# A change to a kernel

A Trainium2 kernel in Tile. Each change is traced through the code before it is run; then its result is given, and at the end why.

## The inputs

From the reference program:

~~~python
D_MODEL = 1024
BATCH = 1
SEQ = 1024
DEPTH = 1
DEC_BATCH = 1
DEC_SEQ = 32
PAST_LEN = 1024
CHUNK = 64
N_HEADS = 8
HEAD_DIM = 64
D_ATTN = N_HEADS * HEAD_DIM
D_CONV = D_MODEL // 2
CONV_WIDTH = 31
D_FF = ((8 * D_MODEL // 3 + 255) // 256) * 256
Q_BLOCK = 128
RMS_EPS = 1e-6
LN_EPS = 1e-5
NEG = -1e30
D_IN = 2 * D_CONV + 3 * D_ATTN + N_HEADS + 2 * D_MODEL
kernel_name = "hybrid_conformer_fox_stream_step"
_drawn_inputs = setup_inputs
def setup_inputs(seed: int = 0) -> dict:
    key = jax.random.key(seed)
    ks = jax.random.split(key, 24)
    L = DEPTH
    def nrm(k, shape, scale):
        return jax.random.normal(k, shape, jnp.float32) * scale
    return {
        "x_prompt": nrm(ks[0], (BATCH, SEQ, D_MODEL), 1.0),
        "x_sample": nrm(ks[1], (DEC_BATCH, DEC_SEQ, D_MODEL), 1.0),
        "cache_k": nrm(ks[2], (L, DEC_BATCH, PAST_LEN, N_HEADS, HEAD_DIM), 1.0),
        "cache_v": nrm(ks[3], (L, DEC_BATCH, PAST_LEN, N_HEADS, HEAD_DIM), 1.0),
        "cache_logf": jax.nn.log_sigmoid(nrm(ks[4], (L, DEC_BATCH, PAST_LEN, N_HEADS), 1.0) + 3.0),
        "state_conv": nrm(ks[5], (L, DEC_BATCH, CONV_WIDTH - 1, D_CONV), 1.0),
        "norm_mix_g": 1.0 + nrm(ks[6], (L, D_MODEL), 0.02),
        "w_in": nrm(ks[7], (L, D_MODEL, D_IN), D_MODEL ** -0.5),
        "b_f": jax.random.uniform(ks[8], (L, N_HEADS), jnp.float32, 1.0, 5.0),
        "w_dw": nrm(ks[9], (L, CONV_WIDTH, D_CONV), CONV_WIDTH ** -0.5),
        "b_dw": nrm(ks[10], (L, D_CONV), 0.02),
        "ln_g": 1.0 + nrm(ks[11], (L, D_CONV), 0.02),
        "ln_b": nrm(ks[12], (L, D_CONV), 0.02),
        "w_conv_pw": nrm(ks[13], (L, D_CONV, D_MODEL), D_CONV ** -0.5),
        "w_attn_o": nrm(ks[14], (L, D_ATTN, D_MODEL), D_ATTN ** -0.5),
        "w_out": nrm(ks[15], (L, D_MODEL, D_MODEL), D_MODEL ** -0.5),
        "norm_ffn_g": 1.0 + nrm(ks[16], (L, D_MODEL), 0.02),
        "w_gate": nrm(ks[17], (L, D_MODEL, D_FF), D_MODEL ** -0.5),
        "w_up": nrm(ks[18], (L, D_MODEL, D_FF), D_MODEL ** -0.5),
        "w_down": nrm(ks[19], (L, D_FF, D_MODEL), D_FF ** -0.5),
        "final_norm_g": 1.0 + nrm(ks[20], (D_MODEL,), 0.02),
    }
def setup_inputs(seed=0):
    import zlib
    import numpy as np
    out = dict(_drawn_inputs(seed))
    spreads = {}
    factors = {'cache_logf': 3.483,
     'b_dw': 4.112,
     'ln_g': 6.708,
     'ln_b': 8.0,
     'norm_ffn_g': 4.089,
     'final_norm_g': 2.942}
    for name, (base, spread) in spreads.items():
        noise = np.random.default_rng([zlib.crc32(name.encode()), seed]).standard_normal(out[name].shape)
        drawn = base * np.exp(spread * noise) if base else spread * noise
        out[name] = __import__('jax').numpy.asarray(drawn.astype(out[name].dtype))
    for name, factor in factors.items():
        out[name] = (out[name] * factor).astype(out[name].dtype)
    return out
~~~

## The kernel

This version passes the check below. Parts that the changes do not touch are left out, as marked.

~~~python
from collections import deque
from contextlib import ExitStack
import concourse.bass as bass
import concourse.tile as tile
from concourse import mybir
from concourse.masks import make_identity
F32 = mybir.dt.float32
FR = mybir.dt.float32r
AF = mybir.ActivationFunctionType
ALU = mybir.AluOpType
PSUM = bass.MemoryType.PSUM
DRAM = bass.MemoryType.DRAM
P = 128
NP = 1024
NS = 32
T = NP + NS
NCH = 3
CH = T // NCH
TT = (128, 128, 96)
KD = 8
H = 8
DC = 512
NFF = 22
W_Q, W_K, W_V, W_F, W_GC, W_GA = 1024, 1536, 2048, 2560, 2568, 3592
HIST = 30
FF_PARTS = (4, 5, 5, 5, 3)
CW = 264
# ... lines 28 to 41 left out
SIG = 13
WARM = 20
A_SUMS = {1: ((0, 0), (1, 1), ALU.add), 2: ((1, 0), (1, 1), ALU.add), 3: ((0, 0),), 4: ((1, 1),),
          5: ((0, 0), (0, 1), ALU.add), 6: ((1, 0), (0, 0), ALU.subtract), 7: ((0, 1), (1, 1), ALU.subtract)}
B_SUMS = {1: ((0, 0), (1, 1), ALU.add), 2: ((0, 0),), 3: ((0, 1), (1, 1), ALU.subtract),
# ... lines 47 to 52 stand in the diff
class Plan:
    def __init__(self, slack):
        self.pe = self.act = self.dve = 0.0
        self.s_free, self.t_free = 0.0, [0.0, 0.0]
        self.slack = slack
# ... lines 58 to 72 left out
class Thread:
    def __init__(self, gen):
        self.gen, self.at, self.alive = gen, 0.0, True
    def run(self, now):
        if not self.alive or (self.at is not None and self.at > now):
            return False
        try:
            before = self.at
            self.at = next(self.gen)
            return not (before is None and self.at is None)
# ... lines 83 to 85 left out
class Stream:
    def __init__(self, gen, rate, tc=None, ahead=0, credit=0.0):
        self.gen, self.rate, self.credit, self.alive = gen, rate, credit, True
        self.tc, self.ahead = tc, ahead
    def step(self):
        try:
            if self.ahead:
                with self.tc.high_priority(self.ahead):
                    next(self.gen)
            else:
                next(self.gen)
        except StopIteration:
            self.alive = False
    def tick(self):
        self.credit += self.rate
        while self.alive and self.credit >= 1.0:
            self.credit -= 1.0
            self.step()
class Builder:
    def __init__(self, ctx, tc, I, O):
        self.tc, self.nc, self.I, self.O = tc, tc.nc, I, O
        pool = lambda **kw: ctx.enter_context(tc.tile_pool(**kw))
# ... lines 108 to 110 left out
        self.rawp = pool(name="raws", bufs=2, side="right")
        self.wtp = pool(name="weights", bufs=4, side="right")
        self.phase = ExitStack()
        pool = lambda **kw: self.phase.enter_context(tc.tile_pool(**kw))
        self.up = pool(name="units", bufs=N_U)
        self.cp = pool(name="chunks", bufs=N_C)
        self.pd = pool(name="psd", bufs=3, space=PSUM)
# ... lines 118 to 126 left out
    def name(self, s):
        self.n += 1
        return f"{s}{self.n}"
# ... lines 130 to 134 left out
        return self.rawp.tile([P, KD, P], F32, tag="raw", name=self.name("raw"))[:, 0:k, :]
    def w_tile(self, s, k):
        return self.wtp.tile([P, KD, P], FR, tag="w", name=self.name(s))[:, 0:k, :]
# ... lines 138 to 141 left out
    def psd(self):
        return self.pd.tile([P, 512], F32, tag="d", name=self.name("pd"))
# ... lines 144 to 178 left out
    def split(self, src, hi, lo, lo_engine=None, hi_engine=None):
        nc = self.nc
        if hi_engine is None:
            nc.scalar.copy(hi, src)
        else:
            hi_engine.tensor_copy(hi, src)
        (lo_engine or nc.gpsimd).tensor_tensor(lo, src, f32(hi), ALU.subtract)
# ... lines 186 to 204 left out
        nc.scalar.activation(a, ps, AF.Identity, bias=eps_tile, scale=scale)
        nc.scalar.activation(r, ps, AF.Ln, bias=eps_tile, scale=scale)
# ... lines 207 to 212 left out
        self.col, at = {}, 0
# ... lines 214 to 217 left out
        self.rows = {}
# ... lines 219 to 221 left out
        self.rows[nm] = self.C(s="row")[:, 0:P]
        engine.dma_start(self.rows[nm][0:n], self.I[nm].rearrange("o (k p) -> (o k) p", p=P))
    def late_loads(self):
        nc, I = self.nc, self.I
# ... lines 226 to 228 left out
        nc.sync.dma_start(self.dwr[0:31], I["w_dw"][0])
        self.st = self.U([DC], s="st")
        nc.sync.dma_start(self.st[0:HIST], I["state_conv"][0, 0])
        self.bf = self.S([P, H])
        nc.sync.dma_start(self.bf, I["b_f"].to_broadcast([P, H]))
        self.wfr = self.U([KD, H], s="wfr")
        nc.sync.dma_start(self.wfr, I["w_in"][0].rearrange("(k p) n -> p k n", p=P)[:, :, W_F:W_F + H])
        self.lf = self.U([17, H], s="lf")
        nc.sync.dma_start(self.lf[:, 8:16, :], I["cache_logf"][0, 0].rearrange("(t p) h -> p t h", p=P))
    def constants(self):
        nc, I = self.nc, self.I
# ... lines 240 to 242 left out
        self.ones = self.K([P, P], "ones")
        nc.vector.memset(self.ones, 1.0)
        self.tri = self.U([P], s="tri")
        nc.gpsimd.affine_select(self.tri, self.ones, pattern=[[1, P]], compare_op=ALU.is_ge, fill=0.0, base=0,
# ... lines 247 to 254 left out
        for _ in range(WARM):
            self.transpose(t[:, 0:P], self.ident, P)
    def vectors(self, names):
        nc = self.nc
        t = self.pst()
        for nm in names:
            o, n = self.col[nm]
            self.transpose(t[:, o:o + n], self.rows.pop(nm)[0:n], n)
        o, e = self.col[names[0]][0], sum(self.col[names[-1]])
        nc.vector.tensor_copy(self.vec[:, o:e], t[:, o:e])
    def late_constants(self):
# ... lines 266 to 268 left out
        at = self.col["ln_b"][0]
        nc.vector.tensor_scalar(self.lnb2, self.vec[:, at:at + 4], 0.5, None, op0=ALU.mult)
# ... lines 271 to 282 left out
        wf = self.wf = self.U([KD, 2 * H], FR, "wf")
        nc.scalar.copy(wf[:, :, 0:H], self.wfr)
        nc.vector.tensor_tensor(wf[:, :, H:2 * H], self.wfr, f32(wf[:, :, 0:H]), ALU.subtract)
# ... lines 286 to 289 left out
    def jobs(self):
        I = self.I
        w_in = I["w_in"][0].rearrange("(k p) n -> p k n", p=P)
        L = []
        win = lambda o: L.append((w_in[:, :, o:o + P], KD))
# ... lines 295 to 299 left out
        self.early, self.late = gates[:16 - LATE], gates[16 - LATE:]
        gate = lambda s, j: win((W_GC, W_GA)[s] + P * j)
        for s, j in self.early:
            gate(s, j)
        for p in range(4):
            win(W_V + P * p)
            win(W_Q + P * p)
# ... lines 307 to 315 stand in the diff
    def w_load(self, i, unit=False):
        if i < len(self.L) and i not in self.raw:
            src, k = self.L[i]
            r = self.U([k, P], s="raw") if unit else self.raw_tile(k)
            self.nc.sync.dma_start(r, src)
            self.raw[i] = r
    def w_split(self, i, unit=False, lo_engine=None, hi_engine=None):
        if i >= len(self.L) or i in self.w:
            return
        self.w_load(i)
        k = self.L[i][1]
        if unit:
            hi, lo = self.U([k, P], FR, "whi"), self.U([k, P], FR, "wlo")
        else:
            hi, lo = self.w_tile("whi", k), self.w_tile("wlo", k)
        with self.tc.high_priority(300):
            self.split(self.raw[i], hi, lo, lo_engine or self.w_engine, hi_engine)
        self.plan.on_act(self.plan.pe, 1.0)
        self.w[i] = (hi, lo)
    def products(self, ps, w, rhs, c, ks, n=CH, cols=None):
        nc = self.nc
        hi, lo = w
        m, total = 0, 3 * len(ks)
        for k in ks:
            xh, xl = rhs(k, c)
            for a, b in ((hi, xh), (hi, xl), (lo, xh)):
                lhs = a[:, k, :] if cols is None else a[:, cols, :]
                nc.tensor.matmul(ps[:, :n], lhs, b, start=(m == 0), stop=(m == total - 1))
                m += 1
                if m % 4 == 0:
                    self.tick()
    def dense(self, rhs, evac, unit_next=False):
        i = self.at
        self.at += 1
# ... lines 350 to 353 left out
        for c in range(NCH):
            ps = self.psd()
            self.products(ps, self.w[i], rhs, c, range(self.L[i][1]))
            evac(c, ps[:, :CH])
        del self.w[i], self.raw[i]
    def dense_group(self, n, rhs, evacs, before=lambda c: None):
        i0 = self.at
        self.at += n
        ks = range(self.L[i0][1])
# ... lines 363 to 366 left out
        for c in range(NCH):
            before(c)
            for i in range(i0, i0 + n):
                ps = self.psd()
                self.products(ps, self.w[i], rhs, c, ks)
                evacs[i - i0](c, ps[:, :CH])
        for i in range(i0, i0 + n):
            del self.w[i], self.raw[i]
    def load_x(self, c, after=lambda r: None):
        nc, I = self.nc, self.I
        tiles = []
        for r, n in enumerate(TT):
            t0 = CH * c + P * r
            x = self.U([NP], s="x")
            e = min(t0 + n, NP)
            nc.sync.dma_start(x[0:e - t0], I["x_prompt"][0, t0:e])
            if e < t0 + n:
                nc.sync.dma_start(x[e - t0:n], I["x_sample"][0])
            tiles.append(x)
            after(r)
        return tiles
    def x_stats(self, c, xs):
# ... lines 389 to 391 left out
        for r, n in enumerate(TT):
            junk = self.U([NP], s="junk")
# ... lines 394 to 423 left out
    def x_feature(self, c, k, xs):
# ... lines 425 to 427 left out
        raw = self.C(s="xT")
# ... lines 429 to 435 left out
        hi, lo = self.C(FR, "xh"), self.C(FR, "xl")
# ... lines 437 to 440 left out
    def x_scaled(self, c, k, xs, t):
# ... lines 442 to 445 left out
        hi, lo = self.C(FR, "xh"), self.C(FR, "xl")
        g = self.g("norm_mix_g", k)
        nc.scalar.activation(hi, t, AF.Copy, scale=g)
        raw = self.C(s="xT")
        nc.scalar.copy(raw, t)
        nc.vector.scalar_tensor_tensor(lo, raw, g, f32(hi), op0=ALU.mult, op1=ALU.subtract)
        self.xn[k, c] = (hi, lo)
        nc.sync.dma_start(self.xT[k, :, CH * c:CH * c + CH], raw)
    def first_products(self, xs):
        nc = self.nc
        stats = self.stats = {c: self.x_stats(c, xs[c]) for c in range(NCH)}
        ps = [self.psd(), self.psd()]
        features = {}
        def products(i, k):
            hi, lo = self.w[i]
            xh, xl = self.xn[k, 0]
            for m, (a, b) in enumerate(((hi, xh), (lo, xh), (hi, xl))):
                nc.tensor.matmul(ps[i][:, :CH], a[:, k, :], b, start=(k + m == 0), stop=(k == 7 and m == 2))
        def step(c, n=1):
# ... lines 465 to 569 left out
    def prep(self, c, xs):
        for _ in self.stats[c]:
            yield
        todo = [self.x_feature(c, k, xs) for k in range(KD)]
        for k in range(KD + 3):
            for i in (k, k - 1, k - 2, k - 3):
                if 0 <= i < KD:
                    next(todo[i], None)
            if c == 1 and k in (0, 1, 3, 6):
                next(self.stats[2])
            yield
    def glu(self, t, c, ps, is_gate, scale=None):
# ... lines 582 to 611 left out
        for src, dst in ((lambda t: self.cut[:, t, :], self.O["conv_prompt"]),
                         (lambda t: self.cus[:, t, NS:], self.O["conv_sample"])):
# ... lines 614 to 620 left out
    def sample_conv(self):
        nc = self.nc
        acc = self.accs = self.C(s="accs")[:, 0:P].rearrange("p (t n) -> p t n", n=NS)
        for t in range(4):
            x = self.U([31, NS], s="taps")
            at = self.cus[:, t, :]
# ... lines 627 to 631 left out
    def conv(self):
        nc = self.nc
        for t in range(4):
            while not self.cu_done.get(t):
                yield
            acc = self.acc[t] = self.U([T], s="acc")
# ... lines 638 to 651 left out
    def norm_conv(self):
        nc, acc, plan = self.nc, self.acc, self.plan
        self.acc = None
        cs = lambda c: slice(CH * c, CH * c + CH)
# ... lines 656 to 665 left out
        for c in range(NCH):
            yield max(plan.ready(e), plan.t_next())
            ps, at = summed(a, c)
# ... lines 669 to 682 left out
        for c in range(NCH):
            yield max(plan.ready(e), plan.t_next())
            ps, at = summed(a, c)
# ... lines 686 to 722 left out
    def forget_products(self):
        nc, I = self.nc, self.I
# ... lines 725 to 737 left out
    def forget(self):
# ... lines 739 to 745 left out
        ws = self.U([9, 16 + 4 * H], s="ws")
# ... lines 747 to 760 left out
        s2 = a
# ... lines 762 to 771 left out
        for _ in range(3):
# ... lines 773 to 801 left out
    def evac_v(self, p, c, ps):
# ... lines 803 to 811 left out
        def part(s):
# ... lines 813 to 817 left out
            for hh in range(2):
                src = vt[:, ts, 64 * hh:64 * hh + 64]
# ... lines 820 to 830 left out
    def evac_k(self, p, c, ps):
# ... lines 832 to 837 left out
        cs = slice(CH * c, CH * c + n)
# ... lines 839 to 869 left out
        hi, lo = self.C(FR, "qh"), self.C(FR, "ql")
        nc.scalar.activation(hi, ps, AF.Copy, scale=-0.125)
# ... lines 872 to 878 left out
    def q_load(self, p, hh, half):
        q = self.U([2, 512], FR, "q")
        src = self.qd[p, :, 64 * hh:64 * hh + 64, 512 * half:512 * half + 512].rearrange("a p n -> p a n")
# ... lines 882 to 884 left out
    def attention(self):
# ... lines 886 to 889 left out
        def prep(n):
            p, hh, g = items[n]
            h = 2 * p + hh
            if g == 0:
                ckb[p, hh] = self.U([NP], s="ckb")
                nc.sync.dma_start(ckb[p, hh], self.cT[0, h:h + 1, 0:NP].to_broadcast([P, NP]))
            if g % 2 == 0:
                qt[p, hh, g // 2] = self.q_load(p, hh, g // 2)
# ... lines 898 to 906 left out
        def scores(n, b):
# ... lines 908 to 919 left out
            mx, z = self.S([P, 1]), self.S([P, 1])
# ... lines 921 to 1032 left out
    def sample_attention(self, u):
        nc, I = self.nc, self.I
        cols = slice(256 * u, 256 * u + 256)
# ... lines 1036 to 1070 left out
        s2 = self.pst()
        for i in range(2):
# ... lines 1073 to 1077 left out
            nc.tensor.matmul(s2[r, 0:NS], q, self.ksf[:, 2 * u + i, :], start=True, stop=True)
        m1, m2, z = self.S([P, 1]), self.S([P, 1]), self.S([P, 1])
        nc.vector.tensor_tensor_reduce(l[:, 0:NP], s, l[:, 0:NP], 1.0, 3e38, ALU.add, ALU.min, m1)
        nc.vector.tensor_tensor_reduce(l[:, NP:T], s2[:, 0:NS], l[:, NP:T], 1.0, m1, ALU.add, ALU.min, m2)
# ... lines 1082 to 1098 left out
        self.transpose(t[0:NS, 0:P], l[:, NP:T], P)
# ... lines 1100 to 1102 left out
        for i in range(2):
# ... lines 1104 to 1106 left out
            r = slice(64 * i, 64 * i + 64)
# ... lines 1108 to 1110 left out
            for hh in range(2):
                b = slice(64 * hh, 64 * hh + 64)
                nc.vector.tensor_copy(self.os[b, p, :], o[b, 32 * hh:32 * hh + 32])
# ... lines 1114 to 1119 left out
    def gates(self, blocks):
        nc = self.nc
        for s, j in blocks:
            def evac(c, ps):
                x = self.C(s="gate")
                if (s, j) in self.late:
                    nc.scalar.copy(x, ps)
                else:
                    nc.scalar.activation(x, ps, AF.Sigmoid)
                nc.sync.dma_start(self.gd[s, j, :, CH * c:CH * c + CH], x)
                if (s, j) == self.late[-3] and c < 2:
# ... lines 1131 to 1133 left out
                if (s, j) == self.late[-1]:
                    self.conv_operand(c)
            self.dense(self.rx, evac)
    def gate_load(self, s, j, c):
        x = self.C(s="gate")
        self.nc.sync.dma_start(x, self.gd[s, j, :, CH * c:CH * c + CH])
        return x
    def conv_operand(self, c):
        nc = self.nc
        for k in range(KD):
            del self.xn[k, c]
        for t in range(4):
            self.cc[t, c] = self.C(FR, "cch"), self.C(FR, "ccl")
            for i, x in enumerate(self.cc[t, c]):
                nc.sync.dma_start(f32(x), self.ccd[t, i, :, CH * c:CH * c + CH])
    def mixers(self, region):
        nc = self.nc
        rc = lambda k, c: self.cc[k, c]
        loaded = self.loaded
        def gated(j):
            for i in (j, j + 1):
                if i < 8 and i not in loaded:
                    loaded[i] = [self.gate_load(0, i, c) for c in range(NCH)]
# ... lines 1157 to 1163 stand in the diff
            self.dense(rc, gated(j))
        self.cc.clear()
        self.drain_threads()
        region.close()
    def pools(self):
        self.phase.close()
        self.phase = ExitStack()
        return lambda **kw: self.phase.enter_context(self.tc.tile_pool(reuse_waits="tile", **kw))
    def tokens_in_pairs(self):
        pool = self.pools()
        self.pa, self.pb = pool(name="first", bufs=N_A), pool(name="second", bufs=N_B)
        self.tp = pool(name="passing", bufs=N_D)
        self.wx = pool(name="weights2", bufs=N_WX)
        self.rawx = pool(name="raws2", bufs=2)
        self.sums = pool(name="sums", bufs=2)
        self.pd = pool(name="psd2", bufs=7, space=PSUM)
        self.pt = pool(name="pst2", bufs=1, space=PSUM)
# ... lines 1181 to 1188 stand in the diff
        return pool.tile([P, 4, CW], dt, tag="q", name=self.name(s))
    def D(self, s="d"):
        return self.tp.tile([P, 2, CW], F32, tag="d", name=self.name(s))
    def start_queue(self, queue, slots):
        self.queue, self.slots, self.raws, self.taken, self.begun = queue, slots, {}, 0, 0
    def fetch(self, ahead):
        while self.begun < min(self.taken + ahead, len(self.queue)):
            i, src = self.begun, self.queue[self.begun]
            k = src.shape[1]
            r = self.raw_in_turn(i % self.slots, k)
            self.nc.sync.dma_start(r, src)
            self.raws[i] = r
            self.begun += 1
    def raw_in_turn(self, i, k):
        if i < 2:
            return self.raw_tile(k)
        return self.rawx.tile([P, KD, P], F32, tag="raw", name=self.name("rawx"))[:, 0:k, :]
    def take(self):
        self.fetch(1)
        r = self.raws.pop(self.taken)
        self.taken += 1
        return r
    def block(self, lo_engine=None):
        r = self.take()
        k = r.shape[1]
        if k <= 4:
            t = self.w_tile("whl", KD)
            hi, lo = t[:, 0:k, :], t[:, 4:4 + k, :]
        else:
            hi, lo = self.w_tile("whi", k), self.w_tile("wlo", k)
        with self.tc.high_priority(150):
            self.split(r, hi, lo, lo_engine)
        return hi, lo
    def block_products(self, ps, w, rhs, n):
        hi, lo = w
        m, total = 0, 3 * hi.shape[1]
        for k in range(hi.shape[1]):
            xh, xl = rhs(k)
            for a, b in ((hi, xh), (hi, xl), (lo, xh)):
                self.nc.tensor.matmul(ps[:, :n], a[:, k, :], b, start=(m == 0), stop=(m == total - 1))
                m += 1
# ... lines 1230 to 1274 stand in the diff
        nc = self.nc
        xts = []
        work = None
        self.z = [{}, {}]
        def xt_load(p, j):
            xts.append(self.D("xt"))
            o = 2 * CW * p
            nc.sync.dma_start(xts[-1].rearrange("p c n -> p (c n)"), self.xT[j, :, o:o + 2 * CW])
        order = [(p, j) for p in range(2) for j in range(8)]
        xt_load(0, 0)
        first = [self.Q(self.pa, s="raw").rearrange("p c n -> p (c n)")[:, 0:NP].rearrange("p (k n) -> p k n", n=P)
# ... lines 1286 to 1292 stand in the diff
            self.fetch(3)
            if n + 1 < len(order):
                xt_load(*order[n + 1])
            wj, xt = w, xts.pop(0)
            w = self.block(nc.vector) if n + 1 < len(order) else None
            sq = self.D("sq")
            for c in range(2):
                if j % 4 == 0:
                    h[j // 4, c] = self.Q((self.pa, self.pb)[p], s="h")
                ps = self.psd()
                self.block_products(ps, wj, lambda k: (x[:, 2 * (k % 2) + c, :] for x in self.mx[p, k // 2]), CW)
                x = h[j // 4, c][:, j % 4, :]
                nc.vector.tensor_add(x, ps[:, :CW], xt[:, c, :])
                o = CW * (2 * p + c)
                nc.sync.dma_start(self.hd[j, :, o:o + CW], x)
                nc.scalar.activation(sq[:, c, :], x, AF.Square)
                if work:
                    next(work, None)
            if acc is None:
                acc = sq
# ... lines 1313 to 1335 stand in the diff
        nc.scalar.activation(r, r, AF.Exp, scale=-0.5)
        nc.vector.scalar_tensor_tensor(a, a, -0.5, r, op0=ALU.mult, op1=ALU.mult)
        nc.vector.tensor_mul(a, a, r)
        nc.vector.scalar_tensor_tensor(r, a, 1.5, r, op0=ALU.add, op1=ALU.mult)
# ... lines 1340 to 1343 left out
        for i in order:
            terms = B_SUMS[i]
            for q in terms[:2]:
                if q not in normed:
                    normed.add(q)
# ... lines 1349 to 1355 left out
            x = h[terms[0]]
            if len(terms) > 1:
                x = self.Q(self.pb, s="sum")
                nc.vector.tensor_tensor(x, h[terms[0]], h[terms[1]], terms[2])
            for q in terms[:2]:
# ... lines 1361 to 1363 left out
            pool = (self.pa, self.pb)[p]
            self.z[p][i] = self.Q(pool, FR, "zh"), self.Q(pool, FR, "zl")
            self.split(x, *self.z[p][i], nc.vector)
            x = None
# ... lines 1368 to 1420 stand in the diff
            r = self.raw_in_turn(2 * self.turn + i, KD)
            self.nc.sync.dma_start(r, src)
            out.append(r)
        self.turn = 1 - self.turn
        return out
    def ffn_up(self):
        nc = self.nc
        order = list(range(NFF)) + [0]
# ... lines 1429 to 1465 stand in the diff
        self.up = pool(name="units2", bufs=34)
        self.pd = pool(name="psd3", bufs=4, space=PSUM)
        self.pS = pool(name="pss3", bufs=1, space=PSUM)
        self.pt = pool(name="pst3", bufs=2, space=PSUM)
        wd = self.I["w_down"][0].rearrange("(k p) n -> p k n", p=P)
        queue, f0 = [], 1
        for nf in FF_PARTS[:-1]:
            queue += [wd[:, f0:f0 + nf, P * j:P * j + P] for j in range(8)]
            f0 += nf
        queue += [wd[:, f:f + 1, :].rearrange("p o (k n) -> p (o k) n", n=P) for f in (*range(f0, NFF), 0)]
        self.start_queue(queue, 2)
        self.h = []
        f0 = 1
        self.fetch(2)
        w = self.block()
        def hidden(f0, nf):
            out = [(self.U([T], FR, "hh"), self.U([T], FR, "hl")) for _ in range(nf)]
            xs = [self.U([T], s="hid") for _ in range(nf)]
            chunks = [slice(CH * c, CH * c + CH) for c in range(NCH)]
            for cs in chunks if f0 == 1 else (slice(0, T),):
                for f, x in enumerate(xs):
                    nc.sync.dma_start(x[:, cs], self.hidd[(f0 + f) % NFF, :, cs])
            for cs in chunks:
                for x, (hi, lo) in zip(xs, out):
                    self.split(x[:, cs], hi[:, cs], lo[:, cs], nc.vector)
            return out
        hid = hidden(f0, FF_PARTS[0])
        for part, nf in enumerate(FF_PARTS):
# ... lines 1494 to 1498 left out
            for j in range(KD):
                if part == 0:
                    h = self.U([T], s="h")
                    nc.sync.dma_start(h, self.hd[j])
                    self.h.append(h)
                h, wj = self.h[j], w
                self.fetch(2)
                if j < KD - 1 or part + 2 < len(FF_PARTS):
                    w = self.block()
                if j == 4:
                    nxt = hidden(f0, FF_PARTS[part + 1])
                for c in range(NCH):
                    ps = self.psd()
                    self.block_products(ps, wj, lambda k: rh(k, c), CH)
                    s = h[:, CH * c:CH * c + CH]
                    nc.vector.tensor_add(s, ps[:, :CH], s)
            hid = nxt
    def last_part(self, nf, rh):
        nc, I = self.nc, self.I
        ws = []
        for f in range(nf):
            r = self.take()
            hi, lo = self.U([KD, P], FR, "whi"), self.U([KD, P], FR, "wlo")
            self.split(r, hi, lo)
            ws.append((hi, lo))
        self.gf = self.U([NP], s="gf")
        nc.sync.dma_start(self.gf, I["final_norm_g"].rearrange("(o n) -> o n", o=1).to_broadcast([P, NP]))
        self.npair = 0
        ht = []
        for c in range(NCH - 1):
            for j in range(KD):
                ps = self.psd()
                m = 0
                for f in range(nf):
                    xh, xl = rh(f, c)
                    hi, lo = ws[f]
# ... lines 1535 to 1541 left out
            if c == 0:
                self.streams.append(Stream(self.residual_rows(ht), ROW_RATE))
# ... lines 1544 to 1547 left out
        for r, n in enumerate(TT):
# ... lines 1549 to 1552 left out
            for s, (a, e) in enumerate(parts):
                ps = self.psd()
                cols = slice(a, e)
# ... lines 1556 to 1605 left out
    def write_rows(self, c, r, x, ss, y):
# ... lines 1607 to 1612 left out
        last, rest = ss[:n, m:m + 1], ss[:n, m - 1:m]
# ... lines 1614 to 1619 left out
        if c < NCH - 1:
            nc.vector.tensor_mul(rstd[:n], rstd[:n], q[:n])
            for s in range(2):
                cols = slice(512 * s, 512 * s + 512)
# ... lines 1624 to 1630 left out
        e = min(t0 + n, NP)
# ... lines 1632 to 1634 left out
    def build(self):
        nc = self.nc
        self.xn, self.sg, self.cu, self.cu_done, self.acc = {}, {}, {}, {}, {}
        self.vf, self.v, self.kf, self.k, self.ready = {}, {}, {}, {}, {}
        self.mx, self.z, self.cc = {}, {}, {}
        self.c_done, self.rbc, self.loaded = False, {}, {}
        self.M = {"p": mybir.EngineType.PE, "a": mybir.EngineType.Activation, "d": mybir.EngineType.DVE}
        self.w_engine = nc.gpsimd
        D = lambda shape, s: self.dram.tile(shape, F32, name=s)
        self.xT = D([KD, P, T], "xT")
        self.qd = D([4, 2, P, NP], "qd")
        self.cT = D([2, H, T], "cT")
        self.od = D([4, P, NP], "od")
        self.ccd = D([4, 2, P, T], "ccd")
        self.gd = D([2, KD, P, T], "gd")
        self.md, self.hd = D([KD, P, T], "md"), D([KD, P, T], "hd")
        self.hidd = D([NFF, P, T], "hidd")
# ... lines 1652 to 1657 left out
        with self.tc.manual_schedule(engines={mybir.EngineType.SP}):
            r0 = self.raw[0] = self.raw_tile(KD)
            half = lambda s: nc.sync.dma_start(r0[:, 4 * s:4 * s + 4, :], self.L[0][0][:, 4 * s:4 * s + 4, :])
# ... lines 1661 to 1671 left out
        self.ksf, self.os = self.K([P, 4, NS], "ksf"), self.K([P, 4, NS], "os")
        with self.tc.manual_schedule(engines=set(self.M.values())):
# ... lines 1674 to 1676 left out
        for i in range(4):
            del self.w[i], self.raw[i]
        self.at = 4
        xs.clear()
        cv = Stream(self.conv(), CONV_RATE)
        self.w_engine = nc.vector
        self.streams.append(cv)
# ... lines 1684 to 1687 left out
        region = ExitStack()
# ... lines 1689 to 1691 left out
        self.streams.append(Stream(self.forget(), FORGET_RATE))
        for p in range(4):
# ... lines 1694 to 1696 left out
            if p == 0:
# ... lines 1698 to 1700 left out
                region.close()
                region.enter_context(self.tc.manual_schedule(engines={M["p"]}))
                self.attention()
        self.task(lambda: nc.sync.dma_start(tok("v_sample"), self.vs[0:NS]))
        while self.norm.alive:
# ... lines 1706 to 1715 stand in the diff
        "final_norm_g"]
_OUTS = [("y_prompt", (1, 1024, 1024)), ("y_sample", (1, 32, 1024)), ("k_prompt", (1, 1, 1024, 8, 64)),
         ("v_prompt", (1, 1, 1024, 8, 64)), ("logf_prompt", (1, 1, 1024, 8)), ("conv_prompt", (1, 1, 30, 512)),
         ("k_sample", (1, 1, 32, 8, 64)), ("v_sample", (1, 1, 32, 8, 64)), ("logf_sample", (1, 1, 32, 8)),
         ("conv_sample", (1, 1, 30, 512))]
def kernel(**inputs):
# ... lines 1722 to 1725 left out
    arrays, I, O = {}, {}, {}
    for name in _INS:
        a = _np.ascontiguousarray(inputs[name])
        arrays[f"in_{name}"] = a
        I[name] = nc.dram_tensor(f"in_{name}", a.shape, F32, kind="ExternalInput").ap()
    for name, shape in _OUTS:
        O[name] = nc.dram_tensor(f"out_{name}", shape, F32, kind="ExternalOutput").ap()
    with tile.TileContext(nc) as tc, ExitStack() as ctx:
        Builder(ctx, tc, I, O).build()
    r = _run(nc, [arrays], core_ids=[0])
    return tuple(r.results[0][f"out_{name}"] for name, _ in _OUTS)
~~~

## The check

Each version is built for the chip and then run in the instruction-level simulator with its race detector on. The run must end, and the outputs must be finite and agree with the reference within bounds. A version can fail by a data race, a semaphore race, a deadlock, NaN or inf, wrong values, a read of memory that it has not written, or a refusal by the build. The simulator fills memory that was never written with NaN and refuses most reads of bytes that still belong to an earlier tile. Tile gives a tile its slot at its first write; tiles of one tag take their slots in the order in which the code first writes them, while other ready work may be reordered; a deadlock over slots is found when the kernel is built.

## Change 1, to the kernel above

~~~diff
--- before.py
+++ after.py
@@ -47,6 +47,9 @@
           4: ((1, 0), (0, 0), ALU.subtract), 5: ((1, 1),), 6: ((0, 0), (0, 1), ALU.add), 7: ((1, 0), (1, 1), ALU.add)}
 ORDER = (1, 5, 2, 6, 7, 3, 4)
 EARLY = (1, 5, 7, 4, 3, 2, 6)
+STEPS = {0: "s0", 1: "p0", 2: "s3", 3: "p3", 4: "s4", 5: "p4", 8: "s1", 9: "p1 s2", 10: "p2", 11: "p5", 13: "p6"}
+STEPS_0 = {0: "s0", 1: "p0 s1", 2: "p1 s2", 3: "p2 s3", 4: "p3 s4", 5: "p4 p5", 6: "p6"}
+STEPS_1 = {7: "s0", 8: "p0 s3", 9: "p3 s4", 10: "p4 s1", 11: "p1 s2", 12: "p2 p5", 13: "p6"}
 BANK = {1: "a", 5: "b", 2: "c", 6: "d", 7: "a", 3: "b", 4: "c"}
 def f32(ap):
     return ap.bitcast(F32)
@@ -307,9 +310,10 @@
             win(W_K + P * p)
         for s, j in self.late:
             gate(s, j)
-        w = I["w_conv_pw"][0].rearrange("(k p) n -> p k n", p=P)
-        for j in range(8):
-            L.append((w[:, :, P * j:P * j + P], 4))
+        for w in (I["w_conv_pw"][0], I["w_attn_o"][0]):
+            w = w.rearrange("(k p) n -> p k n", p=P)
+            for j in range(8):
+                L.append((w[:, :, P * j:P * j + P], 4))
         self.L = L
         self.raw, self.w = {}, {}
         self.at = 0
@@ -1157,7 +1161,7 @@
             x = loaded.pop(j)
             def evac(c, ps):
                 nc.vector.tensor_mul(x[c], ps, x[c])
-                nc.sync.dma_start(self.md[j, :, CH * c:CH * c + CH], x[c])
+                (nc.sync if j < 7 else nc.scalar).dma_start(self.md[j, :, CH * c:CH * c + CH], x[c])
             return evac
         self.dense_group(2, rc, (gated(0), gated(1)))
         for j in range(2, 8):
@@ -1181,8 +1185,11 @@
         I = self.I
         rows = lambda w: w.rearrange("(k p) n -> p k n", p=P)
         cols = lambda w, j: w[:, :, P * j:P * j + P]
-        self.start_queue([cols(rows(I["w_attn_o"][0]), j) for j in range(8)] +
-                         [cols(rows(I["w_out"][0]), j) for _ in range(2) for j in range(8)], 4)
+        n = len(self.L)
+        self.start_queue([x for x, _ in self.L[-8:]] + [cols(rows(I["w_out"][0]), j) for _ in range(2) for j in range(8)], 4)
+        for i in range(2):
+            self.raws[i] = self.raw.pop(n - 8 + i)
+        self.begun = 2
         wg, wu = rows(I["w_gate"][0]), rows(I["w_up"][0])
         self.units = [(cols(wg, f), cols(wu, f)) for f in range(NFF)]
     def Q(self, pool, dt=F32, s="q"):
@@ -1230,45 +1237,62 @@
     def attn_out(self):
         nc = self.nc
         late = set(self.late)
-        self.fetch(3)
-        w = self.block()
+        o = []
+        for c in range(4):
+            o.append(self.Q(self.pa, s="o"))
+            e = min(CW, NP - CW * c)
+            nc.sync.dma_start(o[c][:, :, 0:e], self.od[:, :, CW * c:CW * c + e].rearrange("a p n -> p a n"))
+        self.fetch(4)
         def loads(j):
-            out = [self.Q(self.pa, s="gate") for _ in range(2)]
+            out = [self.Q(pool, s="gate") for pool in (self.pa, self.pb if j < 3 else self.pa)]
             for x, src in zip(out, (self.gd[1, j], self.md[j])):
                 nc.sync.dma_start(x.rearrange("p c n -> p (c n)"), src)
+            if (1, j) in late:
+                nc.scalar.activation(out[0], out[0], AF.Sigmoid)
             return out
         oh = {}
+        def products(j, w, g, c):
+            ps = self.psd()
+            self.block_products(ps, w, lambda k: (oh[c][0][:, k, :], oh[c][1][:, k, :]), CW)
+            nc.vector.tensor_mul(g[:, c, :], ps[:, :CW], g[:, c, :])
+        def sums(j, g, m, p):
+            if j % 2 == 0:
+                mx[p, j // 2] = self.Q(self.pb, FR, "mh"), self.Q(self.pb, FR, "ml")
+            cs = slice(2 * p, 2 * p + 2)
+            nc.vector.tensor_add(g[:, cs, :], g[:, cs, :], m[:, cs, :])
+            b = 2 * (j % 2)
+            hi, lo = (x[:, b:b + 2, :] for x in mx[p, j // 2])
+            self.split(g[:, cs, :], hi, lo, nc.vector)
+        mx = {}
+        ws = [self.block() for _ in range(3)]
+        gm = []
         for c in range(4):
-            x = self.Q(self.pa, s="o")
-            e = min(CW, NP - CW * c)
-            with self.tc.high_priority(400):
-                nc.sync.dma_start(x[:, :, 0:e], self.od[:, :, CW * c:CW * c + e].rearrange("a p n -> p a n"))
-            if e < CW:
-                nc.vector.tensor_copy(x[:, :, e:CW], self.os)
+            x = o.pop(0)
+            if c == 3:
+                nc.vector.tensor_copy(x[:, :, NP - CW * c:CW], self.os)
             oh[c] = self.Q(self.pa, FR, "oh"), self.Q(self.pa, FR, "ol")
             self.split(x, *oh[c], nc.vector)
-        x = None
-        mx = {}
-        nxt = loads(0)
-        for j in range(8):
+            x = None
+            if c == 0:
+                gm = [loads(j) for j in range(3)]
+            for j in range(3):
+                products(j, ws[j], gm[j][0], c)
+                if c % 2:
+                    sums(j, *gm[j], c // 2)
+            if c == 2:
+                w = self.block()
+        ws, gm = None, None
+        nxt = loads(3)
+        for j in range(3, 8):
             (g, m), wj = nxt, w
             self.fetch(3)
             nxt = loads(j + 1) if j < 7 else None
             w = self.block()
-            if (1, j) in late:
-                nc.scalar.activation(g, g, AF.Sigmoid)
-            for p in range(2):
-                if j % 2 == 0:
-                    mx[p, j // 2] = self.Q(self.pb, FR, "mh"), self.Q(self.pb, FR, "ml")
-                for c in (2 * p, 2 * p + 1):
-                    ps = self.psd()
-                    self.block_products(ps, wj, lambda k: (oh[c][0][:, k, :], oh[c][1][:, k, :]), CW)
-                    nc.vector.tensor_mul(g[:, c, :], ps[:, :CW], g[:, c, :])
-                cs = slice(2 * p, 2 * p + 2)
-                nc.vector.tensor_add(g[:, cs, :], g[:, cs, :], m[:, cs, :])
-                b = 2 * (j % 2)
-                hi, lo = (x[:, b:b + 2, :] for x in mx[p, j // 2])
-                self.split(g[:, cs, :], hi, lo, nc.vector)
+            for c in range(4):
+                products(j, wj, g, c)
+                if c % 2:
+                    sums(j, g, m, c // 2)
+            g = m = None
         self.mx = mx
         return w
     def out_proj(self, w):
@@ -1286,7 +1310,7 @@
                  for _ in range(2)]
         for r, src in zip(first, self.units[0]):
             nc.sync.dma_start(r, src)
-        self.ahead = self.unit_weights(first, nc.vector, [self.wx] * 6 + [self.wtp])
+        prep = self.unit_weights(first, nc.vector, [self.wx] * 6 + [self.wtp])
         for n, (p, j) in enumerate(order):
             if j == 0:
                 h, acc = {}, None
@@ -1313,23 +1337,20 @@
             else:
                 nc.vector.tensor_add(acc, acc, sq)
             if n in (1, 2, 3, 4, 5, 6):
-                self.unit = next(self.ahead)
+                prep(f"s{n - 1} p{n - 1}")
             if j == 7:
                 for k in range(4):
                     del self.mx[p, k]
                 for _ in work or ():
                     pass
                 work = self.pair_operand(p, h, acc, (EARLY, ORDER)[p])
-        first = None
-        for self.unit in self.ahead:
-            pass
-        self.work = work
+        self.unit, self.work = prep("p6"), work
     def pair_operand(self, p, h, acc, order):
         nc = self.nc
         a, r = self.D("na"), self.D("nr")
         for c in range(2):
             t = self.pst()
-            self.tc.keep_in_program_order(nc.tensor.matmul(t[:, :CW], self.ones, acc[:, c, :], start=True, stop=True))
+            nc.tensor.matmul(t[:, :CW], self.ones, acc[:, c, :], start=True, stop=True)
             nc.scalar.activation(a[:, c, :], t[:, :CW], AF.Identity, bias=self.eps_rms, scale=1.0 / 1024)
             nc.scalar.activation(r[:, c, :], t[:, :CW], AF.Ln, bias=self.eps_rms, scale=1.0 / 1024)
         acc = None
@@ -1368,53 +1389,64 @@
             yield
     def unit_weights(self, r, lo_engine, pools):
         nc = self.nc
-        out = {}
-        for i, pool in zip(ORDER, pools):
-            terms = A_SUMS[i]
-            q = lambda t: r[t[0]][:, 4 * t[1]:4 * t[1] + 4, :]
-            src = q(terms[0])
-            if len(terms) > 1:
-                src = self.sums.tile([P, 4, P], F32, tag="s", name=self.name("ws"))
-                nc.vector.tensor_tensor(src, q(terms[0]), q(terms[1]), terms[2])
-            t = pool.tile([P, KD, P], FR, tag="w", name=self.name("whl"))
-            out[i] = t[:, 0:4, :], t[:, 4:8, :]
-            self.split(src, *out[i], lo_engine)
-            if i == ORDER[-1]:
-                r.clear()
-            yield out
-    def seven_products(self, w, z, between):
+        out, sums = {}, {}
+        def prep(steps):
+            for step in steps.split():
+                at = int(step[1])
+                i = ORDER[at]
+                terms = A_SUMS[i]
+                a = [r[b][:, 4 * h:4 * h + 4, :] for b, h in terms[:2]]
+                if step[0] == "s":
+                    if len(terms) > 1:
+                        sums[i] = self.sums.tile([P, 4, P], F32, tag="s", name=self.name("ws"))
+                        nc.vector.tensor_tensor(sums[i], a[0], a[1], terms[2])
+                else:
+                    t = pools[at].tile([P, KD, P], FR, tag="w", name=self.name("whl"))
+                    out[i] = t[:, 0:4, :], t[:, 4:8, :]
+                    self.split(sums.pop(i, a[0]), *out[i], lo_engine)
+                a = None
+                if len(out) == 7:
+                    r.clear()
+            return out
+        return prep
+    def seven_products(self, w, p, between):
         nc = self.nc
         banks = {}
-        t, s = self.D("t"), self.D("t")
+        t, s, y = self.D("t"), self.D("t"), self.D("y")
         t1, t2, t5 = t[:, 0, :], t[:, 1, :], s[:, 0, :]
+        y0, y1 = y[:, 0, :], y[:, 1, :]
         copies = {1: t1, 5: t5, 2: t2}
+        add = lambda out, a, b, op=ALU.add: nc.vector.tensor_tensor(out, a, b, op)
         for i in ORDER:
             b = BANK[i]
             first = b not in banks
             if first:
                 banks[b] = self.psd()[:, :CW]
-            last = i not in copies
             hi, lo = w[i]
-            zh, zl = z[i]
+            zh, zl = self.z[p][i]
             for k in range(4):
-                for m, (x, y) in enumerate(((hi, zh), (hi, zl), (lo, zh))):
-                    nc.tensor.matmul(banks[b], x[:, k, :], y[:, k, :], start=first and k == m == 0,
-                                     stop=last and k == 3 and m == 2, skip_group_check=True)
-            if not last:
+                for m, (x, z) in enumerate(((hi, zh), (hi, zl), (lo, zh))):
+                    nc.tensor.matmul(banks[b], x[:, k, :], z[:, k, :], start=first and k == m == 0,
+                                     stop=i not in copies and k == 3 and m == 2, skip_group_check=True)
+            between()
+            if i in copies:
                 nc.scalar.copy(copies[i], banks[b])
             if i == 2:
                 nc.gpsimd.tensor_tensor(t2, t2, t5, ALU.add)
                 nc.gpsimd.tensor_tensor(t1, t1, t2, ALU.subtract)
             if i == 6:
-                nc.vector.tensor_tensor(t1, banks["d"], t1, ALU.add)
+                add(t1, banks["d"], t1)
             if i == 7:
-                nc.vector.tensor_tensor(t2, banks["a"], t2, ALU.subtract)
+                add(t2, banks["a"], t2, ALU.subtract)
             if i == 3:
-                nc.vector.tensor_tensor(t1, banks["b"], t1, ALU.add)
+                nc.scalar.activation(y1, banks["b"], AF.Silu)
+                add(t1, banks["b"], t1)
+                nc.vector.tensor_mul(y1, t1, y1)
             if i == 4:
-                nc.vector.tensor_tensor(t2, banks["c"], t2, ALU.add)
-            between()
-        return t2, banks["b"], banks["c"], t1
+                add(t2, banks["c"], t2)
+                nc.scalar.activation(y0, t2, AF.Silu)
+                nc.vector.tensor_mul(y0, banks["c"], y0)
+        return y
     def unit_load(self, f):
         out = []
         for i, src in enumerate(self.units[f]):
@@ -1429,37 +1461,33 @@
         self.turn = 0
         raws = deque([self.unit_load(order[1]), self.unit_load(order[2])])
         w, work = self.unit, self.work
+        self.unit = self.work = None
         for n, f in enumerate(order):
-            cur = w
-            ahead = iter(())
+            cur, prep = w, None
             if raws:
-                lo_engine = nc.gpsimd if n else nc.vector
-                ahead = self.unit_weights(raws.popleft(), lo_engine, [self.wtp] * 3 + [self.wx] * 4)
+                prep = self.unit_weights(raws.popleft(), nc.gpsimd if n else nc.vector, [self.wtp] * 3 + [self.wx] * 4)
+            steps = (STEPS_0, STEPS_1, STEPS)[min(n, 2)]
+            step = 0
             for p in (0, 1) if 0 < n < NFF else (n > 0,):
-                step = 0
                 def between():
                     nonlocal w, step
+                    if prep and step in steps:
+                        w = prep(steps[step])
                     step += 1
-                    w = next(ahead, w)
-                    if n < 2 and p == 0 and n + step > 1:
+                    if n < 2 and p == 0 and n + step > 2:
                         next(work, None)
                 if n == p == 1:
                     for _ in work:
                         pass
-                g0, g1, u0, u1 = self.seven_products(cur, self.z[p], between)
-                y = self.D("y")
-                nc.scalar.activation(y[:, 1, :], g1, AF.Silu)
-                nc.scalar.activation(y[:, 0, :], g0, AF.Silu)
-                nc.vector.tensor_mul(y[:, 1, :], u1, y[:, 1, :])
-                nc.vector.tensor_mul(y[:, 0, :], u0, y[:, 0, :])
+                y = self.seven_products(cur, p, between)
                 o = 2 * CW * p
-                nc.sync.dma_start(self.hidd[f, :, o:o + 2 * CW], y.rearrange("p c n -> p (c n)"))
-            for w in ahead:
-                pass
+                queue = nc.scalar if n == NFF else nc.sync
+                queue.dma_start(self.hidd[f, :, o:o + 2 * CW], y.rearrange("p c n -> p (c n)"))
+                y = None
             if n + 3 < len(order):
                 raws.append(self.unit_load(order[n + 3]))
-            cur = None
-        self.z = w = self.unit = None
+            cur = prep = None
+        self.z = w = None
     def ffn_down(self):
         nc = self.nc
         pool = self.pools()
@@ -1706,10 +1734,17 @@
             self.tick()
         self.gates(self.late)
         self.mixers(region)
+        E = mybir.EngineType
+        region.enter_context(self.tc.manual_schedule(engines={E.PE, E.SP}))
         self.tokens_in_pairs()
         self.out_proj(self.attn_out())
+        region.close()
+        region.enter_context(self.tc.manual_schedule(engines={E.PE, E.SP, E.Activation, E.DVE, E.Pool}))
         self.ffn_up()
+        region.close()
+        region.enter_context(self.tc.manual_schedule(engines={E.PE, E.SP}))
         self.ffn_down()
+        region.close()
         self.phase.close()
 _INS = ["x_prompt", "x_sample", "cache_k", "cache_v", "cache_logf", "state_conv", "norm_mix_g", "w_in", "b_f", "w_dw",
         "b_dw", "ln_g", "ln_b", "w_conv_pw", "w_attn_o", "w_out", "norm_ffn_g", "w_gate", "w_up", "w_down",
~~~

### Trace

1. The hunks in order.
   - New `STEPS`, `STEPS_0` and `STEPS_1` place weight preparation.
   - `L` gains eight `w_attn_o` blocks.
   - `md` row 7 is stored from the scalar queue.
   - The token queue takes its first two raws from `self.raw`.
   - `attn_out` runs j = 0..2 chunk by chunk, with `m` tiles partly in `pb`.
   - `out_proj` calls `prep`, and `keep_in_program_order` goes.
   - `unit_weights` becomes step-driven over tags `w` and `s`.
   - `seven_products` evacuates into `y` earlier.
   - `ffn_up` counts steps over both p, and the last `hidd` store moves to the scalar queue.
   - `build` adds manual schedules.

2. Job list and handover. The queue has 8 + 16 = 24 entries, and `self.L[-8:]` are the same `w_attn_o` blocks as before. The last mixer dense call has i = n-9. `self.raw.pop(n - 8 + i)` needs raws n-8 and n-7, which means a lookahead of two. The lookahead lines of `dense` are left out. `rawp` has two slots, exactly enough for these two, and `raw_in_turn` also assigns queue entries 0 and 1 to `raw_tile`, so the slot accounting agrees. If `dense` also splits block n-8 early, that split is never read and merely repeats work. Nothing printed contradicts the handover.

3. Raw turns in `attn_out`. `begun = 2`, and `fetch(4)` loads entries 2 and 3 into `rawx` (2 slots). Three `block()` calls make `taken` 3, and the fourth, at c = 2, makes it 4. With k = 4 each block uses one `w` tile, so four tiles fill the four slots of `wtp`. At j = 3 `fetch(3)` reaches 7: entries 4 and 5 reuse the slots of raws 0 and 1, already split. The loop j = 3..7 takes five more, nine in all, so the returned `w` is entry 8, the first `w_out` block. The count is right.

4. Values in `attn_out`. For c = 3, `NP - CW * c` = 232, so the DMA fills 0:232 and `self.os` fills 232:264. Does `sums` read a column of `g` before it is multiplied? It runs after odd c on columns 2p and 2p+1, and both products precede it. Is `mx` made before use? At c = 1, j = 0 creates `mx[0, 0]`, j = 1 uses it and j = 2 creates `mx[0, 1]`, which j = 3 fills at b = 2. The late Sigmoid now sits in `loads`, after the DMA and before any product. All bytes have writers.

5. Slots of `pa` and `pb` there. `pa` peaks at c = 3 with one `o`, eight `oh`/`ol` and three gates, 12 tiles. The earlier version held eight plus two pairs of loads, also 12, and z[0] needs 14 later. `pb` holds three `m` and eight `mx` tiles in the first loop, below the 16 `mx` tiles required anyway. No tile waits on a later one.

6. First unit. For n = 1..6 the calls run "s0 p0" to "s5 p5", and "s5" does nothing because `A_SUMS[3]` has one term. "p6" after the loop gives `len(out) == 7`, so the raws clear. Six tiles are in `wx`, one in `wtp`.

7. Could full program order on five engines deadlock over `w` slots in `ffn_up`? `N_WX` is not printed. Six is the smallest count that holds six first-unit tiles at once, so six is tested.
   - n = 0: p0, p1 and p2 take three `wtp` slots beside pos6. p3 at step 3 needs pos0 of `wx`, last read at step 0; p4, p5 and p6 follow at steps 4 to 6, after the reads of pos1 to pos3.
   - n = 1: p0 at step 8 takes the fourth `wtp` slot, since pos6 of the first unit ended with n = 0. p3 and p4 take two free `wx` slots. p1 at 11 needs current pos0, last read at step 7. p2 and p5 at 12 need pos1 (step 8) and pos3 (step 10). p6 at 13 needs pos4 (step 11).
   - n = 2..21: p0 at 1, p3 at 3 and p4 at 5 use free slots. p1 at 9 needs step 7, p2 at 10 needs step 8, p5 at 11 needs step 10 and p6 at 13 needs step 11.

   Every wait points to a matmul earlier in the order. `between()` comes after the matmuls of its position.

8. `sums` has two slots. `STEPS_0` runs s0, p0 s1, p1 s2, p2 s3, p3 s4, p4, so each sum is consumed before a third is needed. In `STEPS_1`, "p0 s3" and "p3 s4" behave alike, and s1 follows p4. Each table contains p0 to p6 once, and every two-term position has its s first. No product reads a missing weight.

9. Raw reuse. n = 0 consumes `order[1]`, and its end loads `order[3]` into the same turn. The last load is at n = 19 (`order[22]`); n = 21 prepares it and n = 22 has `prep = None`. The name `w` is retained, so `cur` is correct.

10. `seven_products`. At i = 3 bank b is final and t1 becomes u1: `y1` = Silu(b) times t1, as before. At i = 4, t2 becomes g0 and c is u0: `y0` = c times Silu(t2), as before. Could ScalarE and VectorE collide when both read bank b? The Trainium skill's PSUM page says even two reads on one bank and quadrant collide, but both accesses go through one tile, and Tile orders different engines on one bank. Copies of banks a, b and c are traced before the accumulating matmuls that reuse those banks. Four banks per call fit `psd2` with seven, because all earlier evacuations precede the eighth.

11. Generator `work`. It advances five times in n = 0 and six in n = 1, p = 0; the rest drains before p = 1 reads z[1]. z[0] was drained in `out_proj`. Its ones-matmul follows its operand in program order, so dropping the extra mark changes no data dependency.

12. Sync-queue reads could outrun scalar-queue stores of `md` and `hidd`. The Trainium skill's DMA page says queues give no such order, only completion semaphores. Both are DRAM tiles whose accesses Tile tracks, so the readers wait.

13. `ffn_down` with SP in order. At j = 4 of part 1, 8 `h`, 10 held and 15 next tiles make 33 of 34 slots, so the loads need no later release. The row streams of the last part are left out in part.

14. The riskiest new access is the weight split into a reused `w` slot under all-engine program order. `STEPS = {... 9: "p1 s2", 10: "p2", 11: "p5", 13: "p6"}` closes it, each entry coming after the last reader. What remains is the unprinted lookahead and pool counts. The forecast is that the version passes.

Verdict before the run: it passes the check (chance of passing: 77 in 100).

### Result

The version passed the check. It also gave the right result on a Trainium2 chip.

## Why change 1 passed

A near version deadlocked:

~~~text
DeadlockException: Deadlock detected!
Tile ol1339_7676 (needed by I-7678, InstTensorTensor from kernel.py::188) is waiting for a slot of tag 'q' of pool 'first' (bufs=14); all of that tag's slots are held by gate1314_7511, gate1315_7512, gate1316_7515, gate1317_7516, gate1318_7519, gate1319_7520, o1306_7492, oh1312_7507, oh1323_7566, oh1332_7625, oh1338_7675, ol1313_7508, ol1324_7567, ol1333_7626.
If the tiles on a line above must be live at the same time, raise bufs= for their tag or give some of them another tag.
  line 1768, in kernel: with tile.TileContext(nc) as tc, ExitStack() as ctx:
~~~

From that version to this one:

~~~diff
--- before.py
+++ after.py
@@ -1245,5 +1245,5 @@
         self.fetch(4)
         def loads(j):
-            out = [self.Q(self.pa, s="gate") for _ in range(2)]
+            out = [self.Q(pool, s="gate") for pool in (self.pa, self.pb if j < 3 else self.pa)]
             for x, src in zip(out, (self.gd[1, j], self.md[j])):
                 nc.sync.dma_start(x.rearrange("p c n -> p (c n)"), src)
~~~

The place that decides it is chunk c = 3 of the first loop in `attn_out`. Pool `first` has 14 slots of tag `q`, by the message. At the lo half of the last split these must be live: the last `o`, four `oh`, four `ol`, and the tiles of `gm` for j = 0, 1, 2. The gate tiles stay live because `products` and `sums` still use columns of c = 3, and `o` because the subtraction reads it.

In the near version both tiles of each `loads(j)` came from `self.pa`: six, so 1 + 4 + 4 + 6 = 15. The message lists exactly 14 holders: six gates, `o1306`, four `oh` and three `ol`. The waiter is `ol1339_7676`, first written by the InstTensorTensor I-7678, the subtraction in `split`. The gates are freed only after products that need this `ol`, and `o` only after the subtraction itself, so the wait closes on itself.

Here `self.pb if j < 3 else self.pa` moves the three `m` tiles to pool `second`, leaving 12. From j = 3 on, eight `oh`/`ol` and two pairs of loads again make 12. The rule comes from the message: tiles live together must not outnumber the tag's slots.

The trace in hindsight. The forecast was right. Step 5 decided it: one `o`, eight `oh`/`ol` and three gates make 12, against 14 slots.

Step 7 is false in "p3 at step 3" and "p4, p5 and p6 follow at steps 4 to 6": `STEPS_0` puts p3 at step 4, p4 and p5 both at step 5, p6 at step 6. None of these comes earlier than the trace has it, so the old reads still precede them and its conclusion stands.

Step 2 rested on left-out `dense` lines, step 7 on an assumed six slots of `wx`, and step 13 partly on left-out row streams. The pass settles that these raise no failure in the check, including the handover of two raws and the slot counts under the manual schedules.

To carry over. When a loop is turned so that several output blocks stay open across all chunks, add up the tiles of each pool tag that are live at the last chunk's split, counting the source tile and both halves, and compare the sum with `bufs`.
